# A change to a kernel

A Trainium2 kernel in raw Bass for eight cores. Each change is traced through the code before it is run; then its result is given, and at the end why.

## The inputs

From the reference program:

~~~python
D_MODEL = 1024
BATCH = 1
SEQ = 1024
DEPTH = 2
CHUNK = 64
N_META = 16
N_A = DEPTH // 2
N_B = DEPTH - N_A
A_DK = 128
A_DV = 128
A_HEADS = D_MODEL // A_DK
HGRN_BLOCK = 16
B_HD = 64
B_HEADS = D_MODEL // B_HD
B_KV_HEADS = 4
B_GROUP = B_HEADS // B_KV_HEADS
WINDOW = 128
WIN_CHUNKS = WINDOW // CHUNK
BAND = N_META + WIN_CHUNKS * CHUNK
T5_BUCKETS = 32
T5_MAX_DIST = 128
D_FF = ((8 * D_MODEL + 3 * 256 - 1) // (3 * 256)) * 256
ALPHA = (2.0 * DEPTH) ** 0.25
BETA = (8.0 * DEPTH) ** -0.25
LN_EPS = 1e-5
RMS_EPS = 1e-6
kernel_name = "yoco_hgrn2_swa_sink_deepnorm"
_drawn_inputs = setup_inputs
def setup_inputs(seed: int = 0) -> dict:
    key = jax.random.key(seed)
    ks = jax.random.split(key, 16)
    s = D_MODEL ** -0.5
    nrm = jax.random.normal
    return {
        "x": nrm(ks[0], (BATCH, SEQ, D_MODEL), jnp.float32),
        "meta_tokens": nrm(ks[1], (N_META, D_MODEL), jnp.float32),
        "w_in_a": nrm(ks[2], (N_A, D_MODEL, 4 * D_MODEL), jnp.float32) * s,
        "lb_logits": nrm(ks[3], (N_A, D_MODEL), jnp.float32),
        "gnorm_a": 1.0 + 0.1 * nrm(ks[4], (N_A, A_DV), jnp.float32),
        "w_out_a": nrm(ks[5], (N_A, D_MODEL, D_MODEL), jnp.float32) * s * BETA,
        "w_kv": nrm(ks[6], (D_MODEL, 2 * B_KV_HEADS * B_HD), jnp.float32) * s,
        "w_q_b": nrm(ks[7], (N_B, D_MODEL, B_HEADS * B_HD), jnp.float32) * s,
        "sinks_b": 0.5 * nrm(ks[8], (N_B, B_HEADS), jnp.float32),
        "w_out_b": nrm(ks[9], (N_B, D_MODEL, D_MODEL), jnp.float32) * s * BETA,
        "rel_bias": 0.5 * nrm(ks[10], (T5_BUCKETS, B_HEADS), jnp.float32),
        "w_ffn_in": nrm(ks[11], (DEPTH, D_MODEL, 2 * D_FF), jnp.float32) * s,
        "w_ffn_out": nrm(ks[12], (DEPTH, D_FF, D_MODEL), jnp.float32) * (D_FF ** -0.5) * BETA,
        "ln_gain": 1.0 + 0.1 * nrm(ks[13], (DEPTH, 2, D_MODEL), jnp.float32),
        "ln_bias": 0.02 * nrm(ks[14], (DEPTH, 2, D_MODEL), jnp.float32),
    }
def setup_inputs(seed=0):
    import zlib
    import numpy as np
    out = dict(_drawn_inputs(seed))
    spreads = {}
    factors = {'meta_tokens': 7.627, 'sinks_b': 91.942, 'rel_bias': 2.752}
    for name, (base, spread) in spreads.items():
        noise = np.random.default_rng([zlib.crc32(name.encode()), seed]).standard_normal(out[name].shape)
        drawn = base * np.exp(spread * noise) if base else spread * noise
        out[name] = __import__('jax').numpy.asarray(drawn.astype(out[name].dtype))
    for name, factor in factors.items():
        out[name] = (out[name] * factor).astype(out[name].dtype)
    return out
~~~

## The kernel

This version passes the check below. Parts that the changes do not touch are left out, as marked.

~~~python
import math
from contextlib import ExitStack
import concourse.bass as bass
import numpy as np
from concourse import mybir
F32 = mybir.dt.float32
F32R = mybir.dt.float32r
ACT = mybir.ActivationFunctionType
ALU = mybir.AluOpType
AX = mybir.AxisListType
CORES = 8
P = 128
D = 1024
# ... lines 14 to 20 left out
KEYS = OWN + SIDE
# ... lines 22 to 26 left out
FF = 2816
FW = 256
FG = FF // FW
HD = 64
BH = D // HD
BATCHES = BH // 4
# ... lines 33 to 39 left out
NL = len(LEVELS)
SIDE_LEVELS = 6
SEG = 256
LW = OWN // 2
# ... lines 44 to 50 stand in the diff
RAW_BIAS = 3
RAW_OUT = 2
RING = 6
EXTRA = 5
# ... lines 55 to 57 left out
HEAD_ORDER = [h for pair in PAIRS for h in pair]
# ... lines 59 to 72 left out
def level_constants():
# ... lines 74 to 76 left out
    for h in LEVELS:
        odd = np.arange(P)[np.arange(P) // h % 2 == 1][None, :]
        parts.append((s // h % 2 == 0) & (s // (2 * h) == odd // (2 * h)))
    return np.concatenate([x.astype(np.float32) for x in parts], axis=1)
C_IDENT, C_LATER, C_MASK = 0, P, 2 * P
CONST_W = 2 * P + NL * LW
F_TILES = [8, 7, 6, 0, 1, 5, 4, 3, 2]
I_TILES = [0, 1] + [2 + c for c in reversed(range(HIST))]
STEPS = [[(0, 0), (1, 0), (0, 1), (1, 1)], [(j, 0) for j in range(FG)]]
WIDE = list(range(2, FG))
# ... lines 87 to 89 left out
OUTS_AFTER = {j: [(j - 1, 0), (j - 1, 1)] for j in WIDE}
OUTS_AFTER[2] = [(1, 1)]
OUTS_AFTER[FG - 2] = [(FG - 3, 0)]
OUTS_AFTER[FG - 1] = [(FG - 2, 0), (FG - 1, 0), (FG - 3, 1), (FG - 2, 1), (FG - 1, 1)]
def product_blocks():
    blocks = []
    def panel(name, units, x=None):
        blocks.append((name, [(u, x) for u in units]))
# ... lines 98 to 107 left out
    def ffn(layer):
        steps = STEPS[layer]
        for s, (j, t) in enumerate(steps):
            panel(("in", layer, j, t), [("in", layer, j, k) for k in range(4)])
            if s > 0:
                jo, to = steps[s - 1]
# ... lines 114 to 133 left out
DONE = {}
for _n, (_name, _w, _x) in enumerate(PIECES):
    DONE[_name] = _n + 1
# ... lines 137 to 148 left out
WEIGHTS = [u for u in UNITS if u[0] != "x"]
WEIGHT_NO = {u: n for n, u in enumerate(WEIGHTS)}
# ... lines 151 to 153 left out
MIXER_DONE = DONE[("i", NG - 1, I_TILES[-1])]
def assign_places():
    free = [0] * RING + [MIXER_DONE] * EXTRA + [DONE[("oa", 1, 0, 0)]] * FFN_ONLY
    held, place, before, since = {}, {}, {}, {}
    for u in WEIGHTS:
        ffn_only = [max(f, DONE[("ob", 1, 1)]) if u[1] == 1 else f for f in free[RING + EXTRA:]]
# ... lines 160 to 172 left out
def raw_places():
    places, turn = [], []
    ends = [start for start, _ in RAW_STAGES[1:]] + [len(UNITS)]
    for (start, more), end in zip(RAW_STAGES, ends):
        oldest = (turn.index(places[-1]) + 1) % len(turn) if places else 0
        turn = [len(turn) + i for i in range(more)] + turn[oldest:] + turn[:oldest]
        places += [turn[i % len(turn)] for i in range(end - start)]
    return places
RAW_PLACE = raw_places()
RAW_TURN = [RAW_PLACE[:n + 1].count(RAW_PLACE[n]) for n in range(len(UNITS))]
def raw_before(n):
    earlier = [m for m in range(n) if RAW_PLACE[m] == RAW_PLACE[n]]
    return earlier[-1] if earlier else None
# ... lines 186 to 199 stand in the diff
    points = [("start", 0, None)]
    def after(name, most=None):
        points.append((name, DONE[name], most))
    for g in range(NG):
        for part, tiles in zip("qgfi", ([0, 1], [0, 1], F_TILES, I_TILES)):
            for t in tiles:
                after((part, g, t), 2 if (part, g, t) == ("i", NG - 1, I_TILES[-1]) or part == "f" and t == F_TILES[-1]
                      else None)
    after(("oa", 0, 0, 0), 4)
    after(("oa", 1, 0, 0), 3)
    after(("oa", 1, 1, 0), 1)
    for n, name in enumerate([("oa", 0, 0, 1), ("oa", 0, 0, 1), ("oa", 0, 1, 1), ("oa", 0, 1, 1)]):
        points.append((("rows", n), DONE[name], 1))
    after(("oa", 1, 1, 1), 4)
    def ffn(layer, after_turn, after_in):
        for s, (j, t) in enumerate(STEPS[layer]):
            if s > 0:
                points.append((("turn", layer, j, t), DONE[("in", layer, j, t)] - 2, after_turn))
# ... lines 218 to 231 stand in the diff
    after(("ob", 1, 1), 2)
    ffn(1, 3, 3)
    return points
SPLITS = {}
_n = 0
for _name, _reach, _most in split_points():
    SPLITS[_name] = []
    while _n < len(UNITS) and FREE_AT[UNITS[_n]] <= _reach and (_most is None or len(SPLITS[_name]) < _most):
        SPLITS[_name].append(UNITS[_n])
# ... lines 241 to 245 left out
def trunk(nc, A, out):
    ctx = ExitStack()
    with ctx:
        def sem(name):
            return ctx.enter_context(nc.semaphore(name))
# ... lines 251 to 257 left out
        with ExitStack() as st:
            YH, YL = ([sb(f"{x}0", [P, KT, OWN], F32R, st)] for x in ("YH", "YL"))
            YH.append(sb("YH1", [P, KT, SIDE], F32R, st))
            YL.append(sb("YL1", [P, KT, SIDE], F32R, st))
# ... lines 262 to 265 left out
        const = sb("const", [P, CONST_W])
        ident = const[:, C_IDENT:C_IDENT + P]
# ... lines 268 to 300 left out
            S = sb("S", [P, GW], F32, st)
# ... lines 302 to 305 left out
        with ExitStack() as st:
# ... lines 307 to 326 left out
            sinkB = sb("sinkB", [P, BH], F32, st)
            sm = sb("sm", [P, 2, 4, 4], F32, st)
            with ExitStack() as sa:
                QK = sb("QK", [P, D], F32, sa)
# ... lines 331 to 334 left out
                PR = [sb(f"PR{i}", [P, 4, 1 + KEYS], F32, sa) for i in range(2)]
# ... lines 336 to 340 left out
        bank = [ctx.enter_context(nc.psum_tensor(f"bank{i}", [P, 512], F32)) for i in range(8)]
        lb_dram = nc.dram_tensor("lb_scratch", [2, D], F32)
        bias_dram = nc.dram_tensor("bias_scratch", [BH, P, VEC_W], F32)
        raw_loaded = [sem(f"raw_loaded{i}") for i in range(RAW_FROM[-1])]
        hi_done, gemm = sem("hi_done"), sem("gemm")
        lo_done, lo_done_pool = sem("lo_done"), sem("lo_done_pool")
# ... lines 347 to 357 left out
        def stream(sp):
            for n, u in enumerate(UNITS):
# ... lines 360 to 363 left out
                elif place >= RAW_FROM[4]:
                    sp.wait_ge(gemm, DONE[("ob", 1, 1)])
                elif place >= RAW_FROM[3]:
                    sp.wait_ge(a_lg, BATCHES)
                elif place >= RAW_FROM[2]:
                    sp.wait_ge(gemm, DONE[("kv", 1)])
# ... lines 370 to 385 left out
        def split_hi(act, point):
            for u in SPLITS[point]:
                n = UNIT_NO[u]
                hi, _, _ = places(u)
                act.wait_ge(raw_loaded[RAW_PLACE[n]], 16 * RAW_TURN[n])
                if FREE_AT[u]:
                    act.wait_ge(gemm, FREE_AT[u])
                if PLACE.get(u, 0) >= RING and u not in BEFORE:
                    act.wait_ge(h_k, NG * HIST)
                    act.wait_ge(x_op, NG)
                    act.wait_ge(l_sc, 8 * NG)
                    if PLACE[u] >= RING + EXTRA:
                        act.wait_ge(o_ao, 2 * NG)
                nc.scalar.activation(hi, raw_of(u), ACT.Copy).then_inc(hi_done, 1)
        def split_lo(dve, point):
            for u in SPLITS[point]:
                n = UNIT_NO[u]
                hi, lo, _ = places(u)
                if not LO_POOL[n]:
                    dve.wait_ge(hi_done, n + 1)
                    nc.vector.tensor_tensor(lo, raw_of(u), hi.bitcast(F32), ALU.subtract)\
                        .then_inc(lo_done, 1)
        def split_pool(pool, point):
            for u in SPLITS[point]:
                n = UNIT_NO[u]
                hi, lo, _ = places(u)
                if LO_POOL[n]:
                    pool.wait_ge(hi_done, n + 1)
                    nc.gpsimd.tensor_tensor(lo, raw_of(u), hi.bitcast(F32), ALU.subtract)\
                        .then_inc(lo_done_pool, 1)
        def product(pe, name, xh, xl, rows, to, first=True, last=True, between=None):
            units = dict(BLOCKS)[name]
            for i, (w, x) in enumerate(units):
# ... lines 419 to 430 left out
                m.then_inc(gemm, 1)
                if between and i + 1 in between:
                    between[i + 1]()
        c_load, c_row, c_bias = sem("c_load"), sem("c_row"), sem("c_bias")
        c_ms, c_lb, c_lbs, c_lbB, c_vec, c_vec_s, c_vec_o = (
            sem(x) for x in ("c_ms", "c_lb", "c_lbs", "c_lbB", "c_vec", "c_vec_s", "c_vec_o"))
# ... lines 437 to 439 left out
        (qg_silu, gn_mul, q_tr, q_ev, f_sig, f_half, f_gate, f_tr, p_ln, k_ev, pads) = (
            sem(x) for x in ("qg_silu", "gn_mul", "q_tr", "q_ev", "f_sig", "f_half", "f_gate", "f_tr",
                             "p_ln", "k_ev", "pads"))
        (h_ln, h_car, h_hi, h_lo, h_tri, h_exp, h_k, v_ev, h_st, s_ev) = (
            sem(x) for x in ("h_ln", "h_car", "h_hi", "h_lo", "h_tri", "h_exp", "h_k", "v_ev", "h_st", "s_ev"))
        (l_odd, l_d, l_even, l_op, l_up, l_sc, l_mp, l_pm) = (
            sem(x) for x in ("l_odd", "l_d", "l_even", "l_op", "l_up", "l_sc", "l_mp", "l_pm"))
        (x_q, x_d, x_k, x_qs, x_op, x_mm, x_ev, o_mm, o_sq, o_chain, o_rs, o_ao, o_tr, y_hi, y_lo) = (
            sem(x) for x in ("x_q", "x_d", "x_k", "x_qs", "x_op", "x_mm", "x_ev", "o_mm", "o_sq", "o_chain", "o_rs",
# ... lines 449 to 530 left out
        def keep_clock(rows, cols, to, n):
            for _ in range(n):
                nc.tensor.matmul(to[:, 0:WARM_W], rows, cols, start=True, stop=True)
# ... lines 534 to 622 left out
        def state_scalar(act, g):
# ... lines 624 to 626 left out
            nc.scalar.activation(S[:, :], bank[2][:, :], ACT.Copy, scale=-1.0).then_inc(s_ev, 1)
# ... lines 628 to 634 left out
        def out_split_scalar(act, g, tiles=(0, 1)):
            for t in tiles:
# ... lines 637 to 639 left out
                nc.scalar.activation(YH[t][:, GROUP * g:GROUP * (g + 1), :], src, ACT.Copy).then_inc(y_hi, 1)
        def q_scalar(act, g):
            for t in range(2):
# ... lines 643 to 646 left out
                nc.scalar.activation(to, src, ACT.Copy, scale=float(P) ** -0.5).then_inc(q_ev, 1)
        def mixer_scalar(act):
            split_hi(act, "start")
            act.dma_start(const[:, :], A["const"]).then_inc(c_load, 16)
# ... lines 651 to 655 left out
            for g in range(NG):
                for k, (part, t) in enumerate([("q", 0), ("q", 1), ("g", 0), ("g", 1)]):
                    n = ROWS[t]
                    act.wait_ge(gemm, DONE[(part, g, t)])
# ... lines 660 to 673 left out
                for k, t in enumerate(F_TILES):
                    n = ROWS[t] if t < 2 else P
                    act.wait_ge(gemm, DONE[("f", g, t)])
# ... lines 677 to 706 left out
                def gate_high(k):
# ... lines 708 to 710 left out
                    nc.scalar.activation(LGH[:, :], LG[k % 2][:, :], ACT.Copy).then_inc(h_hi, 1)
# ... lines 712 to 716 left out
                for b, t in enumerate(I_TILES):
                    n = ROWS[t] if t < 2 else P
                    act.wait_ge(gemm, DONE[("i", g, t)])
# ... lines 720 to 729 left out
                    nc.scalar.activation(to, mix_bank("i", g, t), ACT.Copy).then_inc(v_ev, 1)
# ... lines 731 to 754 left out
                nc.scalar.activation(PX[:, :], bank[4][0:CHUNK, :], ACT.Copy).then_inc(x_ev, 1)
# ... lines 756 to 767 left out
        def level_vector(dve, g, i):
# ... lines 769 to 788 left out
            else:
                dve.wait_ge(l_even, g * (NL - 1) + i)
                nc.vector.tensor_tensor(Ee, Ee, Ke, ALU.mult).then_inc(l_op, 1)
# ... lines 792 to 829 left out
        def cross_vector(dve, g):
# ... lines 831 to 842 left out
            nc.vector.tensor_tensor(QS2[:, :, :], QS[:, :, 0:OWN], DP[:, :, :].broadcast_to([P, GROUP, OWN]),
                                    ALU.mult).then_inc(x_op, 1)
        def out_vector(dve, g, tiles=(0, 1)):
            for t in tiles:
# ... lines 847 to 851 left out
                nc.vector.tensor_scalar(ms, ss, 1.0 / P, RMS_EPS, ALU.mult, ALU.add).then_inc(o_chain, 1)
# ... lines 853 to 877 left out
        def lower_bound(dve):
# ... lines 879 to 883 left out
            nc.vector.tensor_tensor(lrow[:, 5, :], lrow[:, 3, :], lrow[:, 4, :], ALU.mult).then_inc(c_lb, 1)
# ... lines 885 to 887 left out
            nc.vector.tensor_scalar(lrow[:, 1, :], lrow[:, 0, :], -1.0, 1.0, ALU.mult, ALU.add).then_inc(c_lb, 1)
# ... lines 889 to 945 left out
        def mixer_gpsimd(pool):
# ... lines 947 to 957 left out
            for g in range(NG):
# ... lines 959 to 976 left out
                for k, t in enumerate(F_TILES):
# ... lines 978 to 980 left out
                    nc.gpsimd.tensor_tensor(f, f, omB[0:n, :], ALU.mult).then_inc(f_half, 1)
# ... lines 982 to 1032 left out
        n_chain = [[sem(f"n{i}_chain{t}") for t in range(2 if i < 2 else 1)] for i in range(4)]
        n_rs = [[sem(f"n{i}_rs{t}") for t in range(2 if i < 2 else 1)] for i in range(4)]
        n_y = [[sem(f"n{i}_y{t}") for t in range(2 if i < 2 else 1)] for i in range(4)]
        n_tr = [[sem(f"n{i}_tr{t}") for t in range(2 if i < 2 else 1)] for i in range(4)]
        n_hi = [[sem(f"n{i}_hi{t}") for t in range(2 if i < 2 else 1)] for i in range(4)]
        n_lo = [[sem(f"n{i}_lo{t}") for t in range(2 if i < 2 else 1)] for i in range(4)]
        r_load = sem("r_load")
        row_load = [sem(f"row_load{i}") for i in range(4)]
        def norm_half(dve, i, t, f):
            banks, ready = NORM_IN[i](t)
            n, c = ROWS[t], n_chain[i][t]
            r = R[t][0:n, 512 * f:512 * (f + 1)]
            dve.wait_ge(gemm, ready[f])
            nc.vector.scalar_tensor_tensor(out=r, in0=r, scalar=ALPHA, in1=bank[banks[f]][0:n, :],
                                           op0=ALU.mult, op1=ALU.add).then_inc(c, 1)
            dve.wait_ge(c, 2 * f + 1)
            nc.vector.bn_stats(stat[0:n, t, 6 * f:6 * f + 6], r).then_inc(c, 1)
        def norm_stats(dve, i, t, between=None, parts=(0, 1)):
# ... lines 1051 to 1060 left out
        def norm_rows(dve, i, t):
# ... lines 1062 to 1066 left out
            for f in range(2):
                nc.vector.scalar_tensor_tensor(out=r[:, half[f]], in0=r[:, half[f]], scalar=mean,
                                               in1=gainB[0:n, half[f]], op0=ALU.subtract, op1=ALU.mult)\
                    .then_inc(c, 1)
            dve.wait_ge(n_rs[i][t], 1)
            for f in range(2):
                dve.wait_ge(c, 7 + f)
                nc.vector.scalar_tensor_tensor(out=r[:, half[f]], in0=r[:, half[f]], scalar=rstd,
                                               in1=biasB[0:n, half[f]], op0=ALU.mult, op1=ALU.add)\
# ... lines 1076 to 1081 left out
        def norm_tensor(pe, i, t, banks, parts=(0, 1)):
            n = ROWS[t]
            for f in parts:
                pe.wait_ge(n_y[i][t], f + 1)
                for k in range(4):
                    m = nc.tensor.transpose(bank[banks[f]][:, k * P:k * P + n],
                                            R[t][0:n, (4 * f + k) * P:(4 * f + k + 1) * P], ident[0:n, 0:n])
                m.then_inc(n_tr[i][t], 1)
        def norm_scalar(act, i, t, banks):
            n = ROWS[t]
            for f in range(2):
# ... lines 1093 to 1101 stand in the diff
                                        ALU.subtract).then_inc(n_lo[i][t], 1)
        ACC = [[4, 5], [6, 7]]
        f_silu, f_hid, f_htr, f_hhi, f_hlo = (
            [sem(f"ffn{layer}_{x}") for layer in range(2)] for x in ("silu", "hid", "htr", "hhi", "hlo"))
        w_in, w_sg, w_su, w_silu, w_hid, w_hh, w_hl = (
            sem(x) for x in ("w_in", "w_sg", "w_su", "w_silu", "w_hid", "w_hh", "w_hl"))
        def hidden_free(act, j):
            last_out = {2: None, 3: (0, 1), 4: (1, 1)}.get(j, (j - RING_H, 1))
            if last_out:
                act.wait_ge(gemm, DONE[("out", 0, *last_out)])
        def wide_in(pe, j, between=None):
# ... lines 1113 to 1122 left out
            if n == 0:
                for w, _ in units:
                    wait_split(pe, UNIT_NO[w])
                for b, m in enumerate(M_ORDER):
                    between[b]()
                    for k in range(KT):
                        i = part(units[k // 2][0], k, m)
                        if b == 3 and k % 2 == 1:
                            i.then_inc(gemm, 1)
# ... lines 1132 to 1134 left out
            for q, (w, _) in enumerate(units):
                wait_split(pe, UNIT_NO[w])
                for b, m in enumerate(M_ORDER):
                    for k in (2 * q, 2 * q + 1):
                        i = part(w, k, m)
                    if b == 3:
                        i.then_inc(gemm, 1)
                    elif q == 3:
                        i.then_inc(w_in, 1)
        def wide_scalar(act, j):
# ... lines 1145 to 1148 left out
            for c in range(2):
# ... lines 1150 to 1152 left out
                nc.scalar.activation(HWH[j % RING_H][:, c, :], HB[c][:, 0:BOTH], ACT.Copy).then_inc(w_hh, 1)
        def wide_vector(dve, j):
# ... lines 1155 to 1158 left out
            def hidden(c):
                dve.wait_ge(w_silu, 2 * n + c + 1)
                dve.wait_ge(w_su, 2 * n + c + 1)
                nc.vector.tensor_tensor(HB[c][:, 0:BOTH], HB[c][:, 0:BOTH], G[c][:, 0:BOTH], ALU.mult).then_inc(w_hid, 1)
# ... lines 1163 to 1172 left out
            dve.wait_ge(gemm, DONE[("in", 0, j, "w")])
# ... lines 1174 to 1179 left out
        def ffn_tensor(pe, layer, norm):
            steps = STEPS[layer]
            def turn(s):
                n = ROWS[steps[s][1]]
                pe.wait_ge(f_hid[layer], s + 1)
                if s >= 2:
                    pe.wait_ge(f_hlo[layer], s - 1)
                for k in range(2):
                    m = nc.tensor.transpose(bank[2 + s % 2][:, k * P:k * P + n], HB[s % 2][0:n, k * P:(k + 1) * P],
                                            ident[0:n, 0:n])
                m.then_inc(f_htr[layer], 1)
            def out(s, between=None, wide=None):
                j, t = wide or steps[s]
                n = ROWS[t]
                if wide:
                    pe.wait_ge(w_hl, 2 * (j - 1))
                    hh, hl = (x[j % RING_H][:, :, OWN * t:OWN * t + n] for x in (HWH, HWL))
                else:
                    pe.wait_ge(f_hlo[layer], s + 1)
                    hh, hl = HH[s % 2], HL[s % 2]
                units = [("out", layer, j, k) for k in range(2)]
                order = [(k, f) for k in range(2) for f in range(2)]
                if j == FG - 1:
                    order = [(k, f) for f in range(2) for k in range(2)]
                for w in units:
                    wait_split(pe, UNIT_NO[w])
                for i, (k, f) in enumerate(order):
                    at = PLACE[units[k]]
                    sh, sl = hh[:, k, 0:n], hl[:, k, 0:n]
                    to = bank[ACC[t][f]][0:n, :]
                    wh, wl = WH[at][:, 512 * f:512 * (f + 1)], WL[at][:, 512 * f:512 * (f + 1)]
                    nc.tensor.matmul(to, sh, wh, start=j == 0 and k == 0, stop=False)
                    nc.tensor.matmul(to, sh, wl, start=False, stop=False)
                    m = nc.tensor.matmul(to, sl, wh, start=False, stop=j == FG - 1 and k == 1)
                    if i % 2 == 1:
                        m.then_inc(gemm, 1)
                    if between and i == 1:
                        between()
            def middle(s):
                if s > 0:
                    turn(s - 1)
                if steps[s][0] == 0:
                    pe.wait_ge(n_lo[norm][steps[s][1]], 2)
            for s, (j, t) in enumerate(steps):
                n = ROWS[t]
                if s == 0 and layer == 1:
                    norm_tensor(pe, norm, 0, ACC[0], [0])
                    keep_clock(ident, const[:, 0:WARM_W], bank[2], NORM_WARM[1])
                    norm_tensor(pe, norm, 0, ACC[0], [1])
                    keep_clock(ident, const[:, 0:WARM_W], bank[2], NORM_WARM[2])
# ... lines 1230 to 1233 left out
                product(pe, ("in", layer, j, t), XH[t], XL[t], n, bank[s % 2][0:n, :], between={2: lambda: middle(s)})
                if layer == 0 and s == 1:
                    norm_tensor(pe, norm, 1, ACC[1])
                if s > 0:
                    early = layer == 1 and s == len(steps) - 1
                    out(s - 1, (lambda: turn(s)) if early else None)
# ... lines 1240 to 1243 left out
            for j in WIDE:
                if j == 2:
                    wide_in(pe, j, [lambda: pe.wait_ge(f_hid[0], last), lambda: (turn(last), pe.wait_ge(f_hlo[0], last)),
                                    lambda: pe.wait_ge(f_hid[0], last + 1), lambda: pe.wait_ge(f_hlo[0], last + 1)])
                    out(last)
# ... lines 1249 to 1258 stand in the diff
                n = ROWS[steps[s][1]]
                act.wait_ge(f_htr[layer], s + 1)
                if s >= 2:
                    act.wait_ge(gemm, DONE[("out", layer, *steps[s - 2])])
                src = bank[2 + s % 2][:, 0:2 * P].rearrange("p (k c) -> p k c", c=P)[:, :, 0:n]
                nc.scalar.activation(HH[s % 2][:, :, 0:n], src, ACT.Copy).then_inc(f_hhi[layer], 1)
            for s, (j, t) in enumerate(steps):
                n = ROWS[t]
                if j == 0:
                    norm_scalar(act, norm, t, ACC[t])
                    if layer == 0 and t == 0:
                        split_hi(act, ("rows", 2))
                        split_hi(act, ("rows", 3))
                        split_hi(act, ("oa", 1, 1, 1))
                    if layer == 1:
                        split_hi(act, ("ob", 1, 1))
                if s > 0:
                    hidden(s - 1)
                    split_hi(act, ("turn", layer, j, t))
                act.wait_ge(gemm, DONE[("in", layer, j, t)])
# ... lines 1279 to 1281 left out
                split_hi(act, ("in", layer, j, t))
            hidden(len(steps) - 1)
            if layer == 0:
                for j in WIDE:
# ... lines 1286 to 1291 stand in the diff
            def hidden(s):
                n = ROWS[steps[s][1]]
                dve.wait_ge(f_hhi[layer], s + 1)
# ... lines 1295 to 1298 left out
            for s, (j, t) in enumerate(steps):
                n = ROWS[t]
                if j == 0:
                    if t == 0:
                        norm_stats(dve, norm, 0, between=(lambda: split_lo(dve, ("ob", 0, 1))) if layer == 1 else None,
                                   parts=(0, 1) if layer == 1 else (1,))
                        norm_rows(dve, norm, 0)
                        if layer == 0:
                            split_lo(dve, ("rows", 0))
                    norm_split_vector(dve, norm, t, ACC[t])
                    if t == 1:
                        split_lo(dve, ("in", 0, 0, 0))
                        split_lo(dve, ("in", 0, 1, 0))
                    if layer == 0 and t == 0:
                        split_lo(dve, ("rows", 1))
                        norm_stats(dve, norm, 1)
                        split_lo(dve, ("rows", 2))
                    if layer == 1:
                        split_lo(dve, ("norm", 2))
                if s > 0:
                    hidden(s - 1)
                if layer == 0 and s == 1:
                    split_lo(dve, ("oa", 1, 1, 1))
                if s > 0:
                    split_lo(dve, ("turn", layer, j, t))
# ... lines 1324 to 1326 left out
                nc.vector.tensor_tensor(HB[s % 2][0:n, :], bank[s % 2][0:n, FW:2 * FW], G[s % 2][0:n, :], ALU.mult)\
                    .then_inc(f_hid[layer], 1)
                if layer == 0 and s == 0:
                    split_lo(dve, ("rows", 3))
                    norm_rows(dve, norm, 1)
                if layer == 1 and s == 0:
                    split_lo(dve, ("ob", 1, 1))
                if layer == 1 or s > 1:
                    split_lo(dve, ("in", layer, j, t))
            hidden(last)
            if layer == 0:
                for j in WIDE:
                    wide_vector(dve, j)
                    split_lo(dve, ("wide", j))
                    if FG - 4 <= j < FG - 1:
# ... lines 1342 to 1348 stand in the diff
            lambda t: (OB, [DONE[("ob", f, 1)] for f in range(2)]),
            lambda t: (ACC[0], [DONE[("out", 1, FG - 1, 0)] - 1 + f for f in range(2)]),
        ]
        OB = [6, 7]
        (a_q, a_kv, a_qtr, a_ktr, a_qev, a_kev, a_sc, a_lg, a_mx, a_nm, a_e, a_rc, a_tr, a_tev0, a_tev1, a_o, a_on,
         a_otr, a_ohi, a_olo, a_bf, a_bfm, a_sk) = (
# ... lines 1355 to 1360 stand in the diff
                pe.wait_ge(a_q, f + 1)
                for k in range(4):
                    c = 4 * f + k
                    m = nc.tensor.transpose(bank[to][:, k * P:(k + 1) * P], QK[:, c * P:(c + 1) * P], ident)
                m.then_inc(a_qtr, 1)
            def k_turn(t, to):
                n = ROWS[t]
                pe.wait_ge(a_kv, t + 1)
                for k in range(2):
                    m = nc.tensor.transpose(bank[to][:, k * P:k * P + n], KK[t][0:n, k * P:(k + 1) * P],
                                            ident[0:n, 0:n])
                m.then_inc(a_ktr, 1)
            def scores(b):
                if b >= 2:
                    pe.wait_ge(a_lg, b - 1)
                for p in range(2):
                    c = 2 * b + p
                    for par in range(2):
                        r = slice(HD * par, HD * (par + 1))
                        m = nc.tensor.matmul(bank[SC[b % 2][par]][:, p * KEYS:(p + 1) * KEYS], QA[r, c, :],
                                             KA[r, c // 4, :], start=True, stop=True)
# ... lines 1382 to 1387 stand in the diff
                for x in range(4):
                    nc.tensor.transpose(bank[0][:, x * P:(x + 1) * P], PR[b % 2][:, x, 1:1 + OWN], ident)
                    m = nc.tensor.transpose(bank[1][0:SIDE, x * P:(x + 1) * P], PR[b % 2][:, x, 1 + OWN:], ident)
                m.then_inc(a_tr, 1)
            def values(b):
                pe.wait_ge(a_tev0, b + 1)
                pe.wait_ge(a_tev1, b + 1)
                if b >= 2:
                    pe.wait_ge(a_on, b - 1)
                for x in range(4):
                    kv = 2 * (b // 2) + x % 2
                    to = bank[2 + b % 2][:, x * HD:(x + 1) * HD]
                    nc.tensor.matmul(to, PT[0][:, x * P:(x + 1) * P], VV[0][:, kv * HD:(kv + 1) * HD],
                                     start=True, stop=False)
                    m = nc.tensor.matmul(to, PT[1][0:SIDE, x * P:(x + 1) * P],
                                         VV[1][0:SIDE, kv * HD:(kv + 1) * HD], start=False, stop=True)
                m.then_inc(a_o, 1)
            def out_turn(f):
                pe.wait_ge(a_on, 2 * f + 2)
                for k in range(4):
                    c = 4 * f + k
                    m = nc.tensor.transpose(bank[4 + f][:, k * P:(k + 1) * P], QK[:, c * P:(c + 1) * P], ident)
                m.then_inc(a_otr, 1)
            def out_b(hf, kh, between=None):
                ks = slice(4 * kh, 4 * kh + 4)
                product(pe, ("ob", hf, kh), YH[0][:, ks, :], YL[0][:, ks, :], P, bank[OB[hf]][:, :], kh == 0, kh == 1,
                        between)
            pe.wait_ge(n_lo[1][0], 1)
            product(pe, ("qb", 0), XH[0], XL[0], P, bank[0][:, :], between={2: lambda: pe.wait_ge(n_lo[1][0], 2)})
            product(pe, ("kv", 0), XH[0], XL[0], P, bank[2][:, :])
            norm_tensor(pe, 1, 1, ACC[1])
            q_turn(0, 4)
            k_turn(0, 5)
            pe.wait_ge(n_lo[1][1], 2)
            product(pe, ("kv", 1), XH[1], XL[1], SIDE, bank[3][0:SIDE, :])
            def first_scores():
# ... lines 1424 to 1444 stand in the diff
            out_b(0, 0)
            values(3)
            out_b(1, 0, {1: lambda: out_turn(1)})
            pe.wait_ge(a_olo, 2)
            for hf in range(2):
# ... lines 1450 to 1459 stand in the diff
                nc.scalar.activation(QA[:, 4 * f:4 * f + 4, :], src, ACT.Copy).then_inc(a_qev, 1)
            def keys(t):
                n = ROWS[t]
                act.wait_ge(gemm, DONE[("kv", t)])
                nc.scalar.activation(KK[t][0:n, :], bank[2 + t][0:n, 0:2 * P], ACT.Copy)
                nc.scalar.activation(VV[t][0:n, :], bank[2 + t][0:n, 2 * P:], ACT.Copy).then_inc(a_kv, 1)
            def keys_turned(t, at):
                n = ROWS[t]
                act.wait_ge(a_ktr, t + 1)
# ... lines 1469 to 1474 stand in the diff
                                             bias=sm[:, b % 2, 1, x:x + 1], accum_out=sm[:, b % 2, 2, x:x + 1])
                m.then_inc(a_e, 1)
            def turned(b):
# ... lines 1478 to 1512 stand in the diff
        def bias_mask(dve, i):
            dve.wait_ge(a_bf, 16 * 5)
            if i == 0:
# ... lines 1516 to 1518 left out
            if i == 2:
                nc.vector.tensor_scalar(BF[0:CHUNK, :, OWN:OWN + CHUNK], BF[0:CHUNK, :, OWN:OWN + CHUNK],
                                        far[0:CHUNK, 0:1], None, ALU.add).then_inc(a_sk, 1)
# ... lines 1522 to 1531 stand in the diff
                    m = nc.vector.tensor_tensor(
                        L.rearrange("p (a two) c -> p a two c", two=2)[:, :, par, 1:], sc,
                        BF[:, 4 * b:4 * b + 4, :].rearrange("p (a two) c -> p a two c", two=2)[:, :, par, :],
                        ALU.add)
# ... lines 1536 to 1543 stand in the diff
                if b > 0:
                    dve.wait_ge(a_o, b)
                nc.vector.tensor_copy(PT[1][0:SIDE, :], bank[1][0:SIDE, :]).then_inc(a_tev1, 1)
                nc.vector.reciprocal(inv, total).then_inc(a_rc, 1)
            def over_total(b):
                dve.wait_ge(a_rc, b + 1)
                dve.wait_ge(a_o, b + 1)
                to = QK[:, b * 4 * HD:(b + 1) * 4 * HD].rearrange("p (a c) -> p a c", c=HD)
                src = bank[2 + b % 2][:, 0:4 * HD].rearrange("p (a c) -> p a c", c=HD)
                inv = sm[:, b % 2, 3, :].rearrange("p (a o) -> p a o", o=1).broadcast_to([P, 4, HD])
                nc.vector.tensor_tensor(to, src, inv, ALU.mult).then_inc(a_on, 1)
            def out_turned(f):
                dve.wait_ge(a_ohi, f + 1)
                src = bank[4 + f].rearrange("p (k c) -> p k c", c=P)
# ... lines 1558 to 1582 stand in the diff
                for name, to in [(("ln_gain", gainB), ("ln_bias", biasB))[x] for x in part]:
                    pool.dma_start(to[:, :], over_rows(name, i * D, D)).then_inc(row_load[i], 16)
            pool.wait_ge(h_st, NG * HIST - 4)
            rows(0, [0])
# ... lines 1587 to 1595 left out
            def bias_by_key():
                parts = [(0, OWN, OWN + CHUNK - 1), (OWN, CHUNK, OWN - 1), (OWN + CHUNK, META, NEAR_W + OWN - 1)]
                for to, w, at in parts:
                    src = bass.AP(bias_dram, at, [[VEC_W - 1, P], [P * VEC_W, BH], [1, w]])
                    pool.dma_start(BF[:, :, to:to + w], src).then_inc(a_bf, 16)
                pool.dma_start(sinkB[:, :], over_rows("sinks", 0, BH)).then_inc(a_bf, 16)
                pool.dma_start(far[:, :], A["far"]).then_inc(a_bf, 16)
            def ffn_splits(layer):
                for s, (j, t) in enumerate(STEPS[layer]):
# ... lines 1605 to 1607 left out
                    if s > 0:
                        split_pool(pool, ("turn", layer, j, t))
# ... lines 1610 to 1612 left out
                    split_pool(pool, ("in", layer, j, t))
                if layer == 0:
                    for j in WIDE:
                        if j == 5:
                            bias_by_key()
                        if j == FG - 1:
                            norm_gpsimd(pool, 1, 0)
                        split_pool(pool, ("wide", j))
            split_pool(pool, ("i", NG - 1, I_TILES[-1]))
            split_pool(pool, ("oa", 0, 0, 0))
            out_gpsimd(pool, NG - 1)
            split_pool(pool, ("oa", 1, 0, 0))
            split_pool(pool, ("oa", 1, 1, 0))
            norm_gpsimd(pool, 0, 0)
            for n in range(4):
                split_pool(pool, ("rows", n))
            norm_gpsimd(pool, 0, 1)
            split_pool(pool, ("oa", 1, 1, 1))
            ffn_splits(0)
            split_pool(pool, ("out", 0, FG - 1, 1))
# ... lines 1633 to 1643 stand in the diff
            split_pool(pool, ("norm", 2))
            split_pool(pool, ("ob", 1, 1))
            ffn_splits(1)
            norm_gpsimd(pool, 3, 0)
        o_out = sem("o_out")
# ... lines 1649 to 1683 left out
def weight_units(a):
    heads = np.concatenate([np.arange(HD) + HD * h for h in HEAD_ORDER])
# ... lines 1686 to 1752 left out
~~~

## The check

Each version is built for the chip and then run in the instruction-level simulator with its race detector on. The run must end, and the outputs must be finite and agree with the reference within bounds. A version can fail by a data race, a semaphore race, a deadlock, NaN or inf, wrong values, a read of memory that it has not written, or a refusal by the build. The simulator fills memory that was never written with NaN and refuses most reads of bytes that still belong to an earlier tile.

## Change 1, to the kernel above

~~~diff
--- before.py
+++ after.py
@@ -44,7 +44,7 @@
 WARM_W = 256
 START_WARM = 9
 NORM_WARM = [8, 2, 1]
-BATCH_WARM = [4, 0, 3, 0]
+BATCH_WARM = [0, 0, 3, 0]
 RAW = 5
 RAW_EXTRA = 1
 RAW_SIDE = 2
@@ -186,14 +186,10 @@
 def lo_on_gpsimd(u):
     if u[0] == "ob":
         return True
-    if u[0] == "kv" or u[0] == "qb" and u[1] == 1:
-        return u[-1] % 2 == 1
-    if u[0] not in ("in", "out"):
+    if u[0] not in ("in", "out") or u[1] == 0:
         return False
-    n = WEIGHT_NO[u] - WEIGHT_NO[("in", u[1], 0, 0)]
-    if u[:3] == ("in", 1, 1) and u[3] == 1:
-        return False
-    return n in (9, 11) if n < 12 else n % 4 == 3
+    n = WEIGHT_NO[u] - WEIGHT_NO[("in", 1, 0, 0)]
+    return n < 3 or n >= 12 and n % 4 == 3
 LO_POOL = [lo_on_gpsimd(u) for u in UNITS]
 LO_COUNT = [LO_POOL[:n + 1].count(LO_POOL[n]) for n in range(len(UNITS))]
 def split_points():
@@ -218,14 +214,16 @@
             after(("in", layer, j, t), 6 if layer == 0 and s < 3 else after_in)
         if layer == 0:
             for j in WIDE:
-                points.append((("wide", j), DONE[("out", 0, *OUTS_AFTER[j][-1])], 0 if j == FG - 1 else 7))
+                points.append((("wide", j), DONE[("out", 0, *OUTS_AFTER[j][-1])], 1 if j == FG - 1 else 7))
     ffn(0, 0, 3)
-    after(("out", 0, FG - 1, 1), 4)
-    after(("qb", 0), 3)
-    after(("kv", 1), 2)
+    for n in range(2):
+        points.append((("rows1", n), DONE[("out", 0, FG - 1, 1)], 1))
+    after(("out", 0, FG - 1, 1), 1)
+    for n in range(3):
+        points.append((("queries", n), DONE[("qb", 0)], [2, 2, 3][n]))
+    after(("kv", 1), 4)
     for b in range(BATCHES):
-        points.append((("batch", b), DONE[("qb", 1)], [1, 0, 3, 2][b]))
-    points.append((("heads", 0), DONE[("qb", 1)], 4))
+        points.append((("batch", b), DONE[("qb", 1)], 1))
     after(("ob", 0, 0), 3)
     after(("ob", 0, 1), 1)
     points.append((("norm", 2), DONE[("ob", 0, 1)], 6))
@@ -1093,9 +1091,11 @@
                 act.wait_ge(n_tr[i][t], f + 1)
                 src = bank[banks[f]].rearrange("p (k c) -> p k c", c=P)[:, :, 0:n]
                 nc.scalar.activation(XH[t][:, 4 * f:4 * f + 4, :], src, ACT.Copy).then_inc(n_hi[i][t], 1)
-        def norm_split_vector(dve, i, t, banks):
+        def norm_split_vector(dve, i, t, banks, between=None):
             n = ROWS[t]
             for f in range(2):
+                if between and f == 1:
+                    between()
                 dve.wait_ge(n_hi[i][t], f + 1)
                 src = bank[banks[f]].rearrange("p (k c) -> p k c", c=P)[:, :, 0:n]
                 nc.vector.tensor_tensor(XL[t][:, 4 * f:4 * f + 4, :], src, XH[t][:, 4 * f:4 * f + 4, :].bitcast(F32),
@@ -1249,10 +1249,11 @@
                     continue
                 wide_in(pe, j)
                 for jo, to in OUTS_AFTER[j]:
+                    turned = None
                     if (jo, to) == (FG - 1, 1):
                         norm_tensor(pe, 1, 0, ACC[0], [0])
-                    out(None, wide=(jo, to))
-            norm_tensor(pe, 1, 0, ACC[0], [1])
+                        turned = lambda: norm_tensor(pe, 1, 0, ACC[0], [1])
+                    out(None, turned, wide=(jo, to))
         def ffn_scalar(act, layer, norm):
             steps = STEPS[layer]
             def hidden(s):
@@ -1286,6 +1287,7 @@
                     wide_scalar(act, j)
                     split_hi(act, ("wide", j))
                 nc.scalar.activation(set_row[0:1, 1:2], tiny[0:1, 0:1], ACT.Exp)
+                split_hi(act, ("rows1", 0))
                 norm_scalar(act, 1, 0, ACC[0])
         def ffn_vector(dve, layer, norm):
             steps = STEPS[layer]
@@ -1342,7 +1344,9 @@
                         bias_mask(dve, j - (FG - 4))
                 norm_stats(dve, 1, 0)
                 norm_rows(dve, 1, 0)
-                norm_split_vector(dve, 1, 0, ACC[0])
+                split_lo(dve, ("rows1", 0))
+                norm_split_vector(dve, 1, 0, ACC[0], lambda: split_lo(dve, ("rows1", 1)))
+                split_lo(dve, ("out", 0, FG - 1, 1))
         NORM_IN = [
             lambda t: (OA[t], [DONE[("oa", t, f, 1)] for f in range(2)]),
             lambda t: (ACC[t], [DONE[("out", 0, FG - 1, t)] - 1 + f for f in range(2)]),
@@ -1355,6 +1359,7 @@
             sem(x) for x in ("a_q", "a_kv", "a_qtr", "a_ktr", "a_qev", "a_kev", "a_sc", "a_lg", "a_mx", "a_nm", "a_e",
                              "a_rc", "a_tr", "a_tev0", "a_tev1", "a_o", "a_on", "a_otr", "a_ohi", "a_olo", "a_bf",
                              "a_bfm", "a_sk"))
+        a_snk = sem("a_snk")
         SC = [[6, 7], [4, 5]]
         def attn_tensor(pe):
             def q_turn(f, to):
@@ -1382,6 +1387,8 @@
                 m.then_inc(a_sc, 1)
             def turn(b):
                 pe.wait_ge(a_e, b + 1)
+                if b == 0:
+                    pe.wait_ge(a_q, 2)
                 if b > 0:
                     pe.wait_ge(a_tev0, b)
                     pe.wait_ge(a_tev1, b)
@@ -1424,21 +1431,20 @@
                 pe.wait_ge(a_qev, 1)
                 pe.wait_ge(a_kev, 2)
                 scores(0)
+                scores(1)
             product(pe, ("qb", 1), XH[0], XL[0], P, bank[1][:, :], between={1: lambda: k_turn(1, 6), 2: first_scores})
-            scores(1)
+            turn(0)
             q_turn(1, 2)
-            turn(0)
+            values(0)
+            turn(1)
             pe.wait_ge(a_qev, 2)
             scores(2)
-            keep_clock(ident, const[:, 0:WARM_W], bank[3], BATCH_WARM[0])
-            values(0)
-            turn(1)
+            values(1)
             scores(3)
-            values(1)
-            turn(2)
             pe.wait_ge(a_lg, BATCHES)
             out_turn(0)
             keep_clock(ident, const[:, 0:WARM_W], bank[2], BATCH_WARM[2])
+            turn(2)
             values(2)
             turn(3)
             pe.wait_ge(a_olo, 1)
@@ -1450,10 +1456,9 @@
                 out_b(hf, 1)
             keep_clock(ident, const[:, 0:WARM_W], bank[2], NORM_WARM[0])
         def attn_scalar(act):
-            def queries(f):
-                act.wait_ge(gemm, DONE[("qb", f)])
-                nc.scalar.activation(QK[:, 512 * f:512 * (f + 1)], bank[f][:, :], ACT.Copy,
-                                     scale=HD ** -0.5).then_inc(a_q, 1)
+            def queries():
+                act.wait_ge(gemm, DONE[("qb", 0)])
+                nc.scalar.activation(QK[:, 0:512], bank[0][:, :], ACT.Copy, scale=HD ** -0.5).then_inc(a_q, 1)
             def queries_turned(f, at):
                 act.wait_ge(a_qtr, f + 1)
                 src = bank[at].rearrange("p (k c) -> p k c", c=P)
@@ -1469,6 +1474,8 @@
                 src = bank[at][:, 0:2 * P].rearrange("p (k c) -> p k c", c=P)[:, :, 0:n]
                 nc.scalar.activation(KA[:, :, OWN * t:OWN * t + n], src, ACT.Copy).then_inc(a_kev, 1)
             def exps(b):
+                act.wait_ge(a_mx, b + 1)
+                nc.scalar.activation(sm[:, b % 2, 1, :], sm[:, b % 2, 0, :], ACT.Copy, scale=-1.0).then_inc(a_nm, 1)
                 act.wait_ge(a_nm, b + 1)
                 for x in range(4):
                     m = nc.scalar.activation(PR[b % 2][:, x, :], PR[b % 2][:, x, :], ACT.Exp,
@@ -1478,35 +1485,49 @@
                 act.wait_ge(a_tr, b + 1)
                 if b > 0:
                     act.wait_ge(a_o, b)
+                if b + 2 < BATCHES:
+                    sink_column(b + 2)
                 nc.scalar.activation(PT[0][:, :], bank[0][:, :], ACT.Copy).then_inc(a_tev0, 1)
+            def sink_column(b):
+                to = sinkB[:, 4 * b:4 * b + 4].rearrange("p (a o) -> p a o", o=1)
+                return nc.scalar.activation(PR[b % 2][:, :, 0:1], to, ACT.Copy)
             def out_turned(f):
                 act.wait_ge(a_otr, f + 1)
                 src = bank[4 + f].rearrange("p (k c) -> p k c", c=P)
                 nc.scalar.activation(YH[0][:, 4 * f:4 * f + 4, :], src, ACT.Copy).then_inc(a_ohi, 1)
+            split_hi(act, ("rows1", 1))
             split_hi(act, ("out", 0, FG - 1, 1))
-            queries(0)
+            queries()
+            split_hi(act, ("queries", 0))
+            split_hi(act, ("queries", 1))
             keys(0)
             norm_scalar(act, 1, 1, ACC[1])
             queries_turned(0, 4)
             keys_turned(0, 5)
-            split_hi(act, ("qb", 0))
+            act.wait_ge(a_bf, 16 * 5)
+            for b in range(2):
+                m = sink_column(b)
+            m.then_inc(a_snk, 1)
+            split_hi(act, ("queries", 2))
             keys(1)
             keys_turned(1, 6)
             split_hi(act, ("kv", 1))
-            queries(1)
             exps(0)
+            exps(1)
+            turned(0)
             queries_turned(1, 2)
-            exps(1)
-            for b in range(BATCHES):
-                turned(b)
-                if b + 2 < BATCHES:
-                    exps(b + 2)
-                if b == BATCHES - 2:
-                    out_turned(0)
-                split_hi(act, ("batch", b))
-            split_hi(act, ("heads", 0))
+            split_hi(act, ("batch", 0))
+            turned(1)
+            split_hi(act, ("batch", 1))
+            exps(2)
+            out_turned(0)
+            exps(3)
+            turned(2)
+            split_hi(act, ("batch", 2))
+            turned(3)
+            split_hi(act, ("batch", 3))
+            out_turned(1)
             nc.scalar.activation(set_row[0:1, 2:3], tiny[0:1, 0:1], ACT.Silu)
-            out_turned(1)
             split_hi(act, ("ob", 0, 0))
             split_hi(act, ("ob", 0, 1))
             split_hi(act, ("norm", 2))
@@ -1522,10 +1543,12 @@
         def attn_vector(dve):
             def logits(b):
                 L = PR[b % 2]
-                most, neg = sm[:, b % 2, 0, :], sm[:, b % 2, 1, :]
-                if b >= 2:
+                most = sm[:, b % 2, 0, :]
+                if b < 2:
+                    dve.wait_ge(a_snk, 1)
+                else:
                     dve.wait_ge(a_tr, b - 1)
-                nc.vector.tensor_copy(L[:, :, 0:1], sinkB[:, 4 * b:4 * b + 4].rearrange("p (a o) -> p a o", o=1))
+                    dve.wait_ge(a_tev0, b - 1)
                 dve.wait_ge(a_sc, b + 1)
                 for par in range(2):
                     sc = bank[SC[b % 2][par]][:, 0:2 * KEYS].rearrange("p (a c) -> p a c", c=KEYS)
@@ -1536,8 +1559,6 @@
                 m.then_inc(a_lg, 1)
                 dve.wait_ge(a_lg, b + 1)
                 nc.vector.tensor_reduce(most, L[:, :, :], AX.X, ALU.max).then_inc(a_mx, 1)
-                dve.wait_ge(a_mx, b + 1)
-                nc.vector.tensor_scalar(neg, most, -1.0, None, ALU.mult).then_inc(a_nm, 1)
             def turned(b):
                 total, inv = sm[:, b % 2, 2, :], sm[:, b % 2, 3, :]
                 dve.wait_ge(a_tr, b + 1)
@@ -1558,25 +1579,30 @@
                 nc.vector.tensor_tensor(YL[0][:, 4 * f:4 * f + 4, :], src, YH[0][:, 4 * f:4 * f + 4, :].bitcast(F32),
                                         ALU.subtract).then_inc(a_olo, 1)
             norm_stats(dve, 1, 1)
-            split_lo(dve, ("out", 0, FG - 1, 1))
             norm_rows(dve, 1, 1)
+            split_lo(dve, ("queries", 0))
             norm_split_vector(dve, 1, 1, ACC[1])
-            split_lo(dve, ("qb", 0))
+            split_lo(dve, ("queries", 1))
             dve.wait_ge(a_sk, 1)
             dve.wait_ge(a_bfm, 2)
             split_lo(dve, ("kv", 1))
             logits(0)
             logits(1)
-            for b in range(BATCHES):
-                turned(b)
-                if b + 2 < BATCHES:
-                    logits(b + 2)
-                if b == BATCHES - 2:
-                    out_turned(0)
-                over_total(b)
-                split_lo(dve, ("batch", b))
-            split_lo(dve, ("heads", 0))
+            dve.wait_ge(gemm, DONE[("qb", 1)])
+            nc.vector.tensor_scalar(QK[:, 512:1024], bank[1][:, :], HD ** -0.5, None, ALU.mult).then_inc(a_q, 1)
+            turned(0)
+            over_total(0)
+            turned(1)
+            logits(2)
+            over_total(1)
+            logits(3)
+            out_turned(0)
+            turned(2)
+            over_total(2)
+            turned(3)
+            over_total(3)
             out_turned(1)
+            split_lo(dve, ("batch", 3))
             split_lo(dve, ("ob", 0, 0))
         def later_gpsimd(pool):
             def rows(i, part=(0, 1)):
@@ -1633,11 +1659,10 @@
             norm_gpsimd(pool, 1, 1)
             rows_used(1)
             rows(2)
-            for point in [("qb", 0), ("kv", 1)]:
+            for point in [("queries", 2), ("kv", 1)]:
                 split_pool(pool, point)
             for b in range(BATCHES):
                 split_pool(pool, ("batch", b))
-            split_pool(pool, ("heads", 0))
             split_pool(pool, ("ob", 0, 0))
             split_pool(pool, ("ob", 0, 1))
             norm_gpsimd(pool, 2, 0)
~~~

### Trace

1. The hunks in order.
- `BATCH_WARM[0]` goes from 4 to 0.
- `lo_on_gpsimd`: layer 0, kv and qb go to VectorE; layer 1 sends n < 3, and every fourth n from 12, to GpSimd.
- `split_points`: wide FG-1 takes 1; `rows1` 0-1 and `queries` 0-2 are new; kv takes 4, each batch 1; `heads` goes.
- `norm_split_vector` gains `between`.
- The second half of `norm_tensor(pe, 1, 0, ...)` moves inside `out(10,1)`.
- `ffn_scalar` gains the `rows1` 0 split and `ffn_vector` both `rows1` splits.
- `a_snk` is new, and `turn(0)` also waits on `a_q`.
- PE order: `scores(1)` joins `first_scores`; `turn(0)`, `q_turn(1, 2)`, `values(0)`, `turn(1)` now precede the `a_qev` wait (banks 0-7).
- ScalarE: `queries` does half 0 only, it negates the maximum (`sm`, `a_nm`), and `sink_column` writes PR column 0.
- VectorE: it writes QK half 1 from bank 1, and its order changes.
- GpSimd: its split points are renamed.

2. Split totals. The old limits from wide FG-1 to `heads` are 0+4+3+2+(1+0+3+2)+4 = 19. The new ones are 1+2+1+(2+2+3)+4+4 = 19. Before qb1 finishes, old 0+4+3+2 = 9; new 1+2+1+7+4 = 15, at the same reaches, so every unit split early before can still be split early. The order of UNITS is left out. If kv and qb1 fill positions 1-8, then `queries` 2, kv and batch 0 hold the eight ob units, and batches 1-3 hold layer-1 n = 0..2. All eleven are GpSimd's. That agrees with `n < 3`, and with VectorE having no `split_lo` for `queries` 2 and batches 0-2. No fault shows.

3. Does the new unit at wide FG-1 block VectorE before `norm_stats(dve, 1, 0)`? It would if that unit's place were freed only by `out(10,1)`, because PE issues `norm_tensor(pe, 1, 0, ACC[0], [0])` before that out. Places of in(10), out(8) and out(9) free earlier, at wide_in 10, (8,1) and (9,1). The place choice itself is left out; nothing printed forces the late one. The moved transpose runs in `out(None, turned, wide=(10,1))`, which writes ACC[1], banks 6 and 7. The transpose writes banks 4-5 and waits only on `n_y`. No cycle appears.

4. Sinks. `act.wait_ge(a_bf, 16 * 5)` covers the five DMAs of `bias_by_key`, sinkB among them. ScalarE writes column 0 of PR[0] and PR[1], then increments `a_snk`; VectorE waits `a_snk` 1 before the reduce. For b = 2 and 3, `sink_column(b)` runs inside `turned(b - 2)` ahead of the copy that increments `a_tev0`, and `logits(b)` waits `a_tev0` b-1. The Trainium skill gives ScalarE a strict FIFO queue. The earlier transposes read columns from 1 on, and `a_tr` has been waited. This closes.

5. Negation on ScalarE. `exps(b)` waits `a_mx` b+1, writes `sm[:, b % 2, 1, :]`, increments `a_nm` and waits it, so the bias operand is not stale. The reduce of `logits(b+2)` overwrites `sm[..., 0]` after `a_tr` b+1, which follows `a_e` b+1. The sum at `sm[..., 2]` of batch 0 is read by `turned(0)`, ahead of `logits(2)` on VectorE, and `exps(2)` waits `a_mx` 3. This closes.

6. `a_q` now has two incrementing engines. Could `q_turn(0, 4)`, waiting for 1, be met by VectorE? VectorE's increment follows `dve.wait_ge(gemm, DONE[("qb", 1)])`, and qb1 comes after `q_turn(0, 4)` on PE. A value of 2 needs both increments. `turn(0)` writes banks 0 and 1; `a_q` 2 says that both halves have been read out. This closes.

7. `scores(1)` in `first_scores` writes banks 4 and 5. Bank 4 was read by `queries_turned(0, 4)` (`a_qev` 1) and bank 5 by `keys_turned(0, 5)` (part of `a_kev` 2). Both are waited. Heads c = 2, 3 lie in the first QA half. This closes.

8. Bank 2. PE now issues:
`turn(0)`; `q_turn(1, 2)`; `values(0)`; `turn(1)`; `pe.wait_ge(a_qev, 2)`.
`q_turn(1, 2)` waits `a_q` 2, transposes QK 512..1023 into bank 2 columns 0..511 and increments `a_qtr` to 2. The reader is ScalarE: `queries_turned(1, 2)` waits `a_qtr` 2, reads bank 2, writes QA 4..7 and increments `a_qev` to 2.
`values(0)` has `to = bank[2 + b % 2][:, x * HD:(x + 1) * HD]`: bank 2, columns 0..255 for x = 0..3, all 128 partitions. What makes it wait for the reader?

9. The waits of `values(0)` are `a_tev0` 1 and `a_tev1` 1; the `a_on` wait applies only from b = 2. ScalarE's order is `exps(0)`, `exps(1)`, `turned(0)`, `queries_turned(1, 2)`. The increment to `a_tev0` 1 comes from `turned(0)`, one instruction before the read of bank 2, so it cannot cover that read. `a_tev1` 1 comes from VectorE's `turned(0)`, which waits `a_tr` 1 and nothing from `queries_turned`. Hence PE may start `values(0)` as soon as both copies of batch 0 finish, just when ScalarE turns to read the same bank.

10. The removed order put `pe.wait_ge(a_qev, 2)` ahead of `values(0)`; now it comes after. No other wait on PE between `q_turn(1, 2)` and `values(0)` involves `a_qev`. The PE write and ScalarE read overlap on bytes and are unordered. The Trainium skill says that a TensorE write and a ScalarE read of one bank and quadrant together raise a collision, with wrong data read. Had the write come first, heads in QA c = 4 and 5 would hold attention outputs.

11. Remaining order. `turn(1)` waits `a_tev0` 1 and `a_tev1` 1 and needs `a_e` 2. `scores(2)` waits `a_lg` 1 and `a_qev` 2. `logits(3)` needs `a_tev0` 2 from `turned(1)`, which needs `a_o` 1; `out_turn(0)` then gets `a_lg` 4 and `a_on` 2. No cycle shows. Whether a batch 0 unit sits in a raw place gated on `a_lg` 4 is left out, but ScalarE reaches `queries_turned(1, 2)` before `split_hi(act, ("batch", 0))`, so the access of step 9 comes earlier.

12. The finding is bank 2: `values(0)` on PE against `queries_turned(1, 2)` on ScalarE, with no semaphore between them on any schedule. Wrong values would follow from it, but the race detector meets the unordered pair first. The forecast is a data race on PSUM.

Verdict before the run: it fails with a data race (chance of passing: 4 in 100).

### Result

The version failed with a data race.

~~~text
PsumBankConflict: PSUM bank conflict (core 0): PE WRITE(bank2) and the earlier Activation READ(bank2) both use PSUM bank 2, partitions 0-31, and nothing orders them: the earlier instruction is Activation instruction #392 and engine PE is only synchronized with Activation instructions through #391.
Prior Instruction I-5370 : ACT Activation out=[dt.float32@QA_set+512:[[1024, 128], [1, 512]]] in=[dt.float32@bank2_set:[[512, 128], [1, 512]], 0, 1, 0] func=ActivationFunctionType.Copy  update:S[a_qev]++1
Current Instruction I-3646 :  PE Matmult out=[dt.float32@bank2_set:[[512, 128], [1, 64]]] in=[dt.float32@VV0_set:[[256, 128], [1, 64]], dt.float32@PT0_set:[[512, 128], [1, 128]]] start_tensor_calc=True stop_tensor_calc=False tile_size=(128, 128) tile_position=(0, 0) 
  Fi
~~~

## Trying a fix

Steps 8 to 10 already found this fault. Activation #392, I-5370, is `queries_turned(1, 2)` reading all 512 columns of bank2 and incrementing `a_qev`; PE I-3646 is the first matmul of `values(0)`, 64 columns wide. PE knows Activation only through #391, the `a_tev0` copy just before. The message is cut after "Fi".

~~~diff
--- before.py
+++ after.py
@@ -1436,7 +1436,7 @@
             turn(0)
             q_turn(1, 2)
+            pe.wait_ge(a_qev, 2)
             values(0)
             turn(1)
-            pe.wait_ge(a_qev, 2)
             scores(2)
             values(1)
~~~

The wait for `a_qev` 2 now orders the bank 2 read before `values(0)` and still covers `scores(2)`. ScalarE reaches that read after `turned(0)`, which needs only `a_tr` 1, issued earlier, so no cycle forms. The other reuses of banks 0 to 7 in the new order appear covered. The risk is left-out placement: a batch 0 unit whose raw place waits `a_lg` 4 would deadlock, since `logits(3)` needs ScalarE's `turned(1)`. Chance of passing: 85 in 100.

The patched version passed the check.

The run confirms that the moved wait closes the race and exposes no second fault in the simulator; the patched version was not run on a chip. The patch cures the fault and keeps the change's other reordering. It gives up letting `values(0)` and `turn(1)` start before the copy into QA ends. Turning half 1 through bank 3, which `values(1)` writes only after the old wait, is another place to mend, untested. The feared raw-place deadlock, a guess at left-out lines, did not show.

## Why change 1 failed

Two engines may not use one PSUM bank and quadrant unordered; the rule comes from the check's message and the Trainium skill's PSUM page. Before the change, `pe.wait_ge(a_qev, 2)` and `scores(2)` stood before `values(0)`. That page says a simultaneous access raises an error and mostly gives the reader wrong data, so on a chip the copy into QA can be wrong if the two meet (not run).

The trace in hindsight. The forecast was right, and steps 8 to 10 decided it. Step 3 is wrong in one detail that changes nothing: the moved transposes, part `[1]` of `norm_tensor` with `ACC[0]`, write bank 5 only, while bank 4 belongs to part `[0]`, which did not move.

Steps 2 and 3 rest on the left-out order and places of units, and step 11 on a raw place. The failing run shows only that the simulator reached this pair. The patched version keeps the change's splits and their order and passes, which settles these doubts for the simulator.

To carry over. When a wait is moved later on a PE queue, list every PSUM write that now precedes it and check that the waits still ahead of it cover each other engine's last access, read or write, to that bank and quadrant, not just the instruction before that access.
